# A change to a kernel

A Trainium2 kernel in raw Bass. Each change is traced through the code before it is run; then its result is given, and at the end why.

## The inputs

From the reference program:

~~~python
D_MODEL = 1024
BATCH = 1
SEQ = 256
DEPTH = 2
CHUNK = 64
GDN_HEADS = 4
GDN_DK = 128
GDN_DV = 128
CONV_WIDTH = 4
SWA_HEADS = 8
SWA_KV_HEADS = 2
SWA_DH = 64
SWA_WINDOW = 128
SWA_ROT_DIM = SWA_DH // 4
ROPE_THETA = 500000.0
RET_HEADS = 4
RET_DK = 256
RET_DV = 512
RET_THETA = 10000.0
FFN_DENSE = 2816
N_EXPERTS = 8
TOP_K = 2
FFN_EXPERT = 3584
ALPHA = (2.0 * DEPTH) ** 0.25
BETA = (8.0 * DEPTH) ** -0.25
LN_EPS = 1e-5
NORM_EPS = 1e-6
MASK_VALUE = -1e30
A_QK = GDN_HEADS * GDN_DK
A_V = GDN_HEADS * GDN_DV
B_Q = SWA_HEADS * SWA_DH
B_KV = SWA_KV_HEADS * SWA_DH
EVEN_WIDTHS = (2 * A_QK + A_V, A_V, GDN_HEADS, GDN_HEADS, B_Q, B_KV, B_KV)
EVEN_PROJ = 2 * A_QK + 2 * A_V + 2 * GDN_HEADS + B_Q + 2 * B_KV
D_MIX_EVEN = A_V + B_Q
RET_QK = RET_HEADS * RET_DK
RET_V = RET_HEADS * RET_DV
ODD_WIDTHS = (RET_QK, RET_QK, RET_V, RET_V)
ODD_PROJ = 2 * RET_QK + 2 * RET_V
kernel_name = "hybrid_gdn_swa_retention_moe_block"
~~~

The reference program's inputs, by name, type and shape:

~~~text
x: float32 [1, 256, 1024]
c: float32 [1, 1024]
positions: int32 [1, 256]
cond_w: float32 [2, 1024, 6144]
cond_b: float32 [2, 6144]
ln_w: float32 [2, 2, 1024]
ln_b: float32 [2, 2, 1024]
ev_w_in: float32 [1, 1024, 2824]
ev_conv_w: float32 [1, 4, 1536]
ev_a_log: float32 [1, 4]
ev_dt_bias: float32 [1, 4]
ev_gdn_norm_w: float32 [1, 128]
ev_sinks: float32 [1, 8]
ev_w_out: float32 [1, 1024, 1024]
ffn_w_up: float32 [1, 1024, 5632]
ffn_w_down: float32 [1, 2816, 1024]
od_w_in: float32 [1, 1024, 6144]
od_gn_w: float32 [1, 2048]
od_w_out: float32 [1, 2048, 1024]
moe_w_router: float32 [1, 1024, 8]
moe_b_router: float32 [1, 8]
moe_w_up: float32 [1, 8, 1024, 7168]
moe_w_down: float32 [1, 8, 3584, 1024]
~~~

## The kernel

This version passes the check below. Parts that the changes do not touch are left out, as marked.

~~~python
from contextlib import ExitStack
import numpy as np
import concourse.bass as bass
from concourse import mybir
ALU = mybir.AluOpType
ACT = mybir.ActivationFunctionType
AX = mybir.AxisListType
F32 = mybir.dt.float32
F32R = mybir.dt.float32r
I32 = mybir.dt.int32
P = 128
D = 1024
SEQ = 256
NT = SEQ // P
KC = D // P
CHUNK = 64
GH, GD = 4, 128
NTH = NT * GH
CONV_W = 4
QKV = 3 * GH * GD
# ... lines 21 to 23 left out
SROT = SD // 8
RH, RK, RV = 4, 256, 512
FFN = 2816
NE = 8
FFE = 3584
UNIT = 4096
RING = 3
PIECE = UNIT // 2
PART = UNIT // 4
BUFS = 3
ARENA = 25344
# ... lines 35 to 45 left out
NFREQ = RK // 2 + SROT
# ... lines 47 to 78 left out
    at, count, turn = {}, [0] * 8, 0
    def use(*key):
        nonlocal turn
        at[key] = (turn % 8, count[turn % 8])
# ... lines 83 to 89 left out
DOWN_COND = {0: 5, 2: 6, 3: 7}
OD_COND = {0: 8, 1: 9, 2: 10, 3: 11}
# ... lines 92 to 110 left out
def pe_order():
# ... lines 112 to 132 left out
    o += [("hT", 1, i) for i in (2, 3, 0, 1)]
    o += [("ev_out", u, t) for u in range(2) for t in range(NT)]
    o += [("hT", 2, i) for i in range(4)]
# ... lines 136 to 156 stand in the diff
    return o
N_UP = FFE // 256
N_DOWN = FFE // P // 4
N_UNITS = N_UP + N_DOWN
MAX_OVER = 2 * SEQ // (P + 1)
N_ITEMS = NE + MAX_OVER
def item_plan():
    at, count = {}, [0] * 8
    def use(bank, *key):
        at[key] = (bank, count[bank])
# ... lines 167 to 181 left out
class Steps:
    def __init__(self, eng, sem):
        self.eng, self.sem, self.n, self.base = eng, sem, 0, None
    def do(self, ins):
        ins.then_inc(self.sem, 1)
        self.n += 1
        return self.n
    def wait(self, n=None):
        n = self.n if n is None else n
        self.eng.wait_ge(self.sem, n if self.base is None else self.base + n)
    def then(self, ins):
        self.do(ins)
        self.wait()
SEMS = (
    "consts_in x_in c_in convw_in abw_in gates_in sinks_in bias_in gdnw_in ln_in gnw_in ret_in router_in late_in "
    "c_act pads_zero angle_ready trig_ready cond_acc h_ready gate_in gate_exp conv_done q_act k_act v_act squared "
# ... lines 198 to 204 stand in the diff
          ev_gdn_norm_w, ev_sinks, ev_w_out, ffn_w_up, ffn_w_down, od_w_in, od_gn_w, od_w_out,
          moe_w_router, moe_b_router, moe_w_up, moe_w_down, consts, out):
# ... lines 207 to 212 left out
    with ExitStack() as ctx:
        def sb(name, shape, dt=F32):
            return ctx.enter_context(nc.sbuf_tensor(name, shape, dt))
        S = {n: ctx.enter_context(nc.semaphore(n)) for n in SEMS}
# ... lines 217 to 220 left out
        ring = sb("ring", [P, RING * UNIT])
        xs = sb("xs", [P, NT, D])
        hs = sb("hs", [P, NT, D])
        mod = sb("mod", [P, 6 * D])
# ... lines 225 to 231 left out
        ident, ones = cpart["ident"], cpart["ones"]
# ... lines 233 to 235 left out
        def overlay(at, *specs):
            made = []
            with ExitStack() as place:
                if at:
                    place.enter_context(nc.sbuf_tensor(f"before_{specs[0][0]}", [P, at], F32))
                for name, shape, dt in specs:
                    made.append(place.enter_context(nc.sbuf_tensor(name, shape, dt)))
            return made
        W_AT, LO_AT, OWN_AT, TRIG_AT = 2 * D, 2 * D + 2 * BUFS * PART, 4 * D + 2 * BUFS * PART, ARENA - 2 * NT * NFREQ
        hT_hi, w_part, hT_lo = overlay(0, ("hT_hi", [P, KC, SEQ], F32R), ("w_part", [P, BUFS, 2, PART], F32R),
# ... lines 246 to 254 stand in the diff
            at = [0]
            def take(*dims):
# ... lines 257 to 266 left out
        def over_all(a, n):
            return a.unsqueeze(1).broadcast_to([P, n, a.shape[-1]])
# ... lines 269 to 286 left out
        X, Y = th(norm[:, 0:1024]), th(norm[:, 1024:2048])
# ... lines 288 to 305 left out
        sin_t, cos_t = trig[:, 0], trig[:, 1]
# ... lines 307 to 311 left out
        ab_w = tiny(KC, 8)
        gdnw = tiny(P)
        bias_rows = tiny(P)
        cT, eps_n, eps_ln = tiny(KC), tiny(1), tiny(1)
# ... lines 316 to 320 left out
        stats, aggr, rstd = tiny(NT, 2, 6), tiny(NT, 2), tiny(NT)
# ... lines 322 to 325 left out
        ret_d, gnw, r_qk, r_qT = low(RH, 2 * P), low(2, RV), low(NT, 2, RK), low(4, SEQ)
        r_s, r_y = low(3 * P), low(NT, RV)
        r_v = hs[:, :, :].rearrange("p t n -> p (t n)").rearrange("p (a t n) -> p a t n", a=2, t=NT)
        r_g = ln[:, :, :].rearrange("p t n -> p (t n)").rearrange("p (a t n) -> p a t n", a=2, t=NT)
        masks = carver(cst[:, 2 * P:])
        r_tmp = [masks(2, P) for _ in range(4)]
# ... lines 332 to 334 left out
        p_tok, pw_tok = er(NT, P), er(NT, P)
        pwT = mod[:, 4096:4096 + SEQ].rearrange("p (t s) -> p t s", t=NT)
        ye = acc
        ysum = arena[:, 0:W_AT].rearrange("p (t n) -> p t n", t=NT)
        strict, iota = mt(P), mt(P)
        late = mod[:, 0:2 * P]
        rw, rb = mt(KC, NE), mt(NE)
        logit, eq1, eq2, key_, l2 = (mt(NT, NE) for _ in range(5))
        m1, m2, i1, i2, e12, w1, w2 = (mt(NT) for _ in range(7))
        table, pick = mt(6, 2 * NE), mt(6, 2 * NE)
        picked, code, hot, item_no, cnt, over, rank_o = (mt(6), mt(2 * NE), mt(2 * NE), mt(1), mt(NE), mt(NE), mt(NE))
        over_hot, over_id = mt(3, NE), mt(3)
        TWO_PARTS = ("ffn_up", "od_qk")
        units, landed, last_in, before = {}, [0] * RING, [None] * RING, {}
# ... lines 349 to 405 left out
        def to_fill(pe, *key):
            b, n = fills[key]
            if n:
                pe.wait_ge(bank_free[b], n)
            return banks[b], bank_full[b]
        def filled(eng, *key):
            b, n = fills[key]
            eng.wait_ge(bank_full[b], n + 1)
            return banks[b], bank_free[b]
        def taken(eng, *key):
            b, n = fills[key]
            eng.wait_ge(bank_free[b], n + 1)
# ... lines 418 to 428 left out
        def slot_landed(eng, it, a):
            slot, n = a % RING, a // RING
            eng.wait_ge(weights_in[slot], it * (32 * SLOT_USES) + (landed[slot] + 32 * n + 32))
            return ring[:, slot * UNIT:(slot + 1) * UNIT]
        def split(eng, sem, it, n):
            eng.wait_ge(S[sem], it * (2 * N_UNITS) + ({"w_hi": N_PARTS, "w_lo": n_low["w_lo"]}[sem] + n))
# ... lines 435 to 528 left out
        def _(pe):
# ... lines 530 to 538 left out
            def cond(l, u):
                i = cond_n[0]
                cond_n[0] += 1
                bank, full = to_fill(pe, "cond", l, u)
                pe.wait_ge(S["cond_acc"], i + 1)
                mm(bank[:], ones, acc[:, i % 2], start=True, stop=True).then_inc(full, 1)
            def three(bank, lhs, rhs, start, stop):
                mm(bank, lhs[0], rhs[1], start=start, stop=False)
                mm(bank, lhs[1], rhs[0], start=False, stop=False)
                return mm(bank, lhs[0], rhs[0], start=False, stop=stop)
# ... lines 549 to 559 left out
            def part(*key):
                sem, count = low_mark[key]
                pe.wait_ge(S[sem], count)
                return [part_buffer(key, i) for i in range(2)]
            def project(key, stage, n=512):
                for j in range(4):
                    w = part(*key, j)
                    if j == 0:
                        outs = [to_fill(pe, *key, t) for t in range(NT)]
                    for t in range(NT):
                        taken(pe, "hT", stage, j // 2 * 2 + t)
                        bank, full = outs[t]
                        for k in range(2):
                            kk = 2 * j + k
                            last = three(bank[:, 0:n], [a[:, kk, t * P:(t + 1) * P] for a in (hT_hi, hT_lo)],
                                         [a[:, k] for a in w], kk == 0, kk == KC - 1)
                        if j == 3:
# ... lines 577 to 597 stand in the diff
                    w = part("ev_in", u, j)
# ... lines 599 to 605 left out
                    if j < 3:
                        last.then_inc(S["piece_used"], 1)
# ... lines 608 to 756 left out
            turn(1, lambda half, t: taken(pe, "pv", t) if half else pe.wait_ge(S["mix_ready"], t + 1), (2, 3, 0, 1))
# ... lines 758 to 766 stand in the diff
                        ch = 4 * i + j
# ... lines 768 to 772 left out
                        if j < parts - 1:
# ... lines 774 to 781 stand in the diff
                bank, full = to_fill(pe, "ffn_T", u)
                for j in range(2):
                    for t in range(NT):
                        last = nc.tensor.transpose(bank[:, (2 * j + t) * P:(2 * j + t + 1) * P],
                                                   ff_a[:, u % 2, t, j * P:(j + 1) * P], ident)
                last.then_inc(full, 1)
            for u in range(FFN // 256):
                project(("ffn_up", u), 2)
                if u - 1 in UP_COND:
# ... lines 791 to 852 stand in the diff
            bank, full = to_fill(pe, "rank")
            mask = [table[:, 2 + t, 0:NE] for t in range(NT)]
# ... lines 855 to 858 left out
            mm(bank[:, 2 * NE:3 * NE], ones, mask[1], start=False, stop=True).then_inc(full, 1)
            def gather(fill):
# ... lines 861 to 939 left out
        def _(act):
# ... lines 941 to 952 left out
            def cond(l, u):
                if l == 1:
                    if u < 10:
                        act.wait_ge(S["h_ready"], 8)
                    else:
                        act.wait_ge(S["ln_done"], 4)
                bank, free = filled(act, "cond", l, u)
                scale = 1.0 if u // 2 in (1, 4) else 0.0
                f(mod[:, 512 * u:512 * u + 512], bank[:], ACT.Copy, bias=scale).then_inc(free, 1)
            def copy(key, to, view=None, func=ACT.Copy, scale=1.0):
                bank, free = filled(act, *key)
                src = bank[:] if view is None else view(bank)
                f(to, src, func, scale=scale).then_inc(free, 1)
            def turned(stage, order=(0, 1, 2, 3)):
                for i in order:
                    half, t = i // 2, i % 2
                    bank, _ = filled(act, "hT", stage, i)
                    f(hT_hi[:, 4 * half:4 * half + 4, t * P:(t + 1) * P], bank[:].rearrange("p (k s) -> p k s", k=4),
                      ACT.Copy).then_inc(S["turn_hi"], 1)
            at = [0]
            def split_to(end):
                for key in split_order[at[0]:end]:
                    n = part_no[key]
                    if n >= BUFS:
                        part_read(act, split_order[n - BUFS])
                    f(part_buffer(key, 0), slot_part(act, key), ACT.Copy).then_inc(S["w_hi"], 1)
                at[0] = max(at[0], end)
            def split_ahead(*key):
                split_to(parts_ahead(key))
            heads = lambda b: b[:].rearrange("p (h j) -> p h j", h=GH)
# ... lines 983 to 988 stand in the diff
            split_to(BUFS)
# ... lines 990 to 1064 left out
            def deviations(var_ready, done, first, eps):
                for t in range(NT):
                    act.wait_ge(S[var_ready], first + t + 1)
                    f(rstd[:, t:t + 1], aggr[:, t, 1:2], ACT.Sqrt, bias=eps).then_inc(S[done], 1)
# ... lines 1069 to 1074 left out
            def ffn_turned(u):
                bank, _ = filled(act, "ffn_T", u)
                f(ffT_hi[:, 2 * u:2 * u + 2], bank[:].rearrange("p (j s) -> p j s", j=2), ACT.Copy) \
                    .then_inc(S["rows_hi"], 1)
            for u in range(FFN // 256):
                split_ahead("ffn_up", u)
                for t in range(NT):
                    if u >= 2:
                        taken(act, "ffn_up", u - 2, t)
                    bank, _ = filled(act, "ffn_up", u, t)
                    f(ff_s[:, u % 2, t], bank[:, 0:256], ACT.Silu).then_inc(S["ffn_silu"], 1)
                if u - 1 in UP_COND:
# ... lines 1087 to 1125 stand in the diff
            f(e12, e12, ACT.Exp).then_inc(S["route_exp"], 1)
            for half in range(2):
                bank, _ = filled(act, "gather", half)
                f(heT_hi[:, 4 * half:4 * half + 4], heads(bank), ACT.Copy).then_inc(S["tok_hi"], 1)
            def item(it, late=0):
                def take(key, to, view, func=ACT.Copy):
                    bank, free = item_filled(act, it, *key)
                    f(to, view(bank), func).then_inc(free, 1)
# ... lines 1134 to 1143 left out
                for u in range(N_UNITS):
                    if 1 <= u <= N_UP:
                        item_taken(act, it, "up", (u - 3) % N_UP, ago=int(u < 3))
                        bank, _ = item_filled(act, it, "up", u - 1)
                        f(e_s[:, (u - 1) % 2], bank[:, 0:256], ACT.Silu).then_inc(S["e_silu"], 1)
# ... lines 1149 to 1152 left out
                    if 1 <= u <= N_UP:
                        bank, _ = item_filled(act, it, "act_T", u - 1)
                        f(eT_hi[:, 2 * u - 2:2 * u], bank[:, 0:256].rearrange("p (j s) -> p j s", j=2),
                          ACT.Copy).then_inc(S["act_hi"], 1)
                    if u == N_UP + 1:
                        for half in range(2):
                            bank, _ = item_filled(act, it, "gather", half)
# ... lines 1160 to 1168 stand in the diff
            deviations("resid_var", "resid_rstd", 3 * NT, eps_ln)
        @block.vector
        def _(dve):
            V = Steps(dve, S["dve_step"])
            tt, ts, stt = nc.vector.tensor_tensor, nc.vector.tensor_scalar, nc.vector.scalar_tensor_tensor
            quad = lambda a, t: a[:, GH * t:GH * t + GH]
            heads = lambda b: b[:].rearrange("p (h j) -> p h j", h=GH)
# ... lines 1176 to 1229 left out
            def turned(stage, order=(0, 1, 2, 3)):
                for n, i in enumerate(order):
# ... lines 1232 to 1234 left out
                    to = (slice(None), slice(4 * half, 4 * half + 4), slice(t * P, (t + 1) * P))
                    tt(hT_lo[to], bank[:].rearrange("p (k s) -> p k s", k=4), hT_hi[to].bitcast(F32),
                       ALU.subtract).then_inc(free, 1)
            at = [0]
            def split_to(end):
                for key in split_order[at[0]:end]:
                    if low_mark[key][0] != "w_lo":
                        continue
                    dve.wait_ge(S["w_hi"], part_no[key] + 1)
                    tt(part_buffer(key, 1), slot_part(dve, key), part_buffer(key, 0).bitcast(F32),
                       ALU.subtract).then_inc(S["w_lo"], 1)
# ... lines 1246 to 1251 stand in the diff
                bank, free = filled(dve, *key)
                dve.wait_ge(S["rows_hi"], rows_n[0])
                hi, lo = to
                tt(lo, view(bank), hi.bitcast(F32), ALU.subtract).then_inc(free, 1)
# ... lines 1256 to 1268 left out
            def layer_norm(stage):
# ... lines 1270 to 1273 left out
                for t in range(NT):
                    V.wait()
                    nc.vector.bn_aggr(aggr[:, t], stats[:, t]).then_inc(S["resid_var"], 1)
                dve.wait_ge(S["ln_in"], 32 * (stage + 1))
                for t in range(NT):
                    dve.wait_ge(S["resid_rstd"], NT * stage + t + 1)
                    V.then(nc.vector.reciprocal(rstd[:, t:t + 1], rstd[:, t:t + 1]))
                    V.then(ts(hs[:, t], hs[:, t], aggr[:, t, 0:1], rstd[:, t:t + 1], ALU.subtract, ALU.mult))
# ... lines 1282 to 1287 stand in the diff
            modulate(0, 0)
            turned(0)
# ... lines 1290 to 1484 left out
            def ffn_turned(u):
                rows_turned(("ffn_T", u), [a[:, 2 * u:2 * u + 2] for a in (ffT_hi, ffT_lo)],
                            lambda b: b[:].rearrange("p (j s) -> p j s", j=2))
            for u in range(FFN // 256):
# ... lines 1489 to 1494 left out
                    tt(ff_a[:, u % 2, t], ff_s[:, u % 2, t], bank[:, 256:512], ALU.mult).then_inc(free, 1)
                if u in UP_COND:
# ... lines 1497 to 1505 stand in the diff
                for half in range(2):
                    residual(0, 5, ("ffn_down", t, half), t, half)
# ... lines 1508 to 1567 stand in the diff
            taken(dve, "router")
            iota8 = over_all(iota[:, 0:NE], NT)
# ... lines 1570 to 1577 left out
            tt(e12, m2, m1, ALU.subtract).then_inc(S["route_in"], 1)
# ... lines 1579 to 1592 left out
            V.do(nc.vector.tensor_copy(table[:, 0:2, 0:NE], places))
# ... lines 1594 to 1606 stand in the diff
                V.then(ts(over_hot[:, i], code[:, NE:], float(NE + i), None, ALU.is_equal))
                V.do(tt(over_hot[:, i], over_hot[:, i], iota[:, 0:NE], ALU.mult))
            V.wait()
# ... lines 1610 to 1642 stand in the diff
                    bank, free = item_filled(dve, it, "back", i)
                    to = ysum[:, i // 2, 512 * (i % 2):512 * (i % 2) + 512]
                    tt(to, to, bank[:], ALU.add).then_inc(free, 1)
            def item(it, late=0):
# ... lines 1647 to 1651 left out
                for u in range(N_UNITS):
# ... lines 1653 to 1664 left out
                    if 1 <= u <= N_UP:
                        dve.wait_ge(S["act_hi"], it * N_UP + u)
                        bank, free = item_filled(dve, it, "act_T", u - 1)
                        to = slice(2 * u - 2, 2 * u)
                        tt(eT_lo[:, to], bank[:, 0:256].rearrange("p (j s) -> p j s", j=2),
                           eT_hi[:, to].bitcast(F32), ALU.subtract).then_inc(free, 1)
# ... lines 1671 to 1685 stand in the diff
            add_back(dve.value_load(over_int[0:1, 3:4], min_val=0, max_val=MAX_OVER) + NE)
# ... lines 1687 to 1693 left out
        def _(pool):
# ... lines 1695 to 1721 left out
            def split_to(*key):
                end = parts_ahead(key)
                for k in split_order[at[0]:end]:
                    if low_mark[k][0] == "w_lo_pool":
                        pool.wait_ge(S["w_hi"], part_no[k] + 1)
                        tt(part_buffer(k, 1), slot_part(pool, k), part_buffer(k, 0).bitcast(F32),
                           ALU.subtract).then_inc(S["w_lo_pool"], 1)
                at[0] = end
# ... lines 1730 to 1750 left out
            for h in range(RH):
                pool.wait_ge(S["gnw_in"], 16 * min(h + 2, RH))
                split_to("od_g", h)
                for t in range(NT):
                    taken(pool, "od_g", h, t)
                    tt(r_g[:, h % 2, t], r_g[:, h % 2, t], gnw[:, h % 2], ALU.mult).then_inc(S["od_gate"], 1)
                if h + 2 < RH:
                    pool.wait_ge(S["od_gate"], NT * h + NT)
                    load_gnw(h + 2)
                if h == 0:
                    pool.wait_ge(S["h_ready"], 12)
# ... lines 1762 to 1773 stand in the diff
def kernel(**inputs):
# ... lines 1775 to 1785 left out
~~~

## The check

Each version is built for the chip and then run in the instruction-level simulator with its race detector on. The run must end, and the outputs must be finite and agree with the reference within bounds. A version can fail by a data race, a semaphore race, a deadlock, NaN or inf, wrong values, a read of memory that it has not written, or a refusal by the build. The simulator fills memory that was never written with NaN and refuses most reads of bytes that still belong to an earlier tile.

## Change 1, to the kernel above

~~~diff
--- before.py
+++ after.py
@@ -136,21 +136,18 @@
     for u in range(FFN // 256):
         o += [("ffn_up", u, t) for t in range(NT)] + ([("cond", 1, UP_COND[u - 1])] if u - 1 in UP_COND else [])
         o += [("ffn_T", u - 1)] if u else []
-    o += [("ffn_T", FFN // 256 - 1)]
-    o += [("ffn_down", t, h) for t in range(NT) for h in range(2)] + [("cond", 1, u) for u in DOWN_COND.values()]
+    o += [("ffn_down", t, h) for t in range(NT) for h in range(2)] + [("ffn_T", FFN // 256 - 1)] + [("cond", 1, u) for u in DOWN_COND.values()]
     o += [("hT", 3, i) for i in range(4)]
-    for h in range(RH + 1):
-        if h < RH:
-            o += [("od_qk", h, t) for t in range(NT)]
+    for h in range(RH):
+        o += [("od_qk", h, t) for t in range(NT)]
         if h:
-            o += [("cond", 1, OD_COND[h - 1])]
-            o += [("ret_y", h - 1, t) for t in range(NT)]
-        if h < RH:
-            o += [("od_v", h, t) for t in range(NT)] + [("ret_T", h, t) for t in range(NT)]
-            o += [("od_g", h, t) for t in range(NT)] + [("ret_s", h)]
+            o += [("cond", 1, OD_COND[h - 1])] + [("ret_y", h - 1, t) for t in range(NT)]
+        o += [("od_v", h, t) for t in range(NT)] + [("ret_T", h, t) for t in range(NT)]
+        o += [("od_g", h, t) for t in range(NT)] + [("ret_s", h)]
         if h:
             o += [("ret_yT", h - 1, t) for t in range(NT)]
-    o += [("od_out", t, h) for t in range(NT) for h in range(2)]
+    o += [("cond", 1, OD_COND[RH - 1])] + [("od_out", t, i) for t in range(NT) for i in range(2)]
+    o += [("ret_y", RH - 1, t) for t in range(NT)] + [("ret_yT", RH - 1, t) for t in range(NT)]
     o += [("hT", 4, i) for i in range(4)]
     o += [("router",), ("rank",)]
     o += [("gather", 0), ("gather", 1)]
@@ -198,7 +195,7 @@
     "qk_norm rope_done k_raw g_rhs b_rhs exp_row dec_exp e_col q_dec level_mask y0_ready score_sub sink_sub "
     "prob_exp sink_exp v_first ssq_ready o_rstd z_w mix_ready resid_var resid_rstd ln_done ffn_silu down_units "
     "od_rope od_gate ret_var ret_rstd ret_y route_in route_exp rank_in over_ready p_ready e_silu w_hi w_lo w_lo_pool "
-    "turn_hi rows_hi piece_used act_hi tok_hi back_zero out_done "
+    "turn_hi rows_hi nw_hi nw_lo zeroed piece_used act_hi tok_hi back_zero out_done "
     "dve_step last_step"
 ).split()
 def trunk(nc, x, c, positions, cond_w, cond_b, ln_w, ln_b, ev_w_in, ev_conv_w, ev_a_log, ev_dt_bias,
@@ -246,9 +243,10 @@
                                        ("hT_lo", [P, KC, SEQ], F32R))
         ffT_hi, ffT_lo = overlay(OWN_AT, ("ffT_hi", [P, FFN // P, SEQ], F32R), ("ffT_lo", [P, FFN // P, SEQ], F32R))
         yT_hi, yT_lo = overlay(OWN_AT, ("yT_hi", [P, RH * RV // P, SEQ], F32R), ("yT_lo", [P, RH * RV // P, SEQ], F32R))
-        w_hi, w_lo, eT_hi, eT_lo, heT_hi, heT_lo = overlay(
-            W_AT, *((n, [P, 3, PIECE], F32R) for n in ("w_hi", "w_lo")),
-            *((n, [P, FFE // P, P], F32R) for n in ("eT_hi", "eT_lo")), *((n, [P, KC, P], F32R) for n in ("heT_hi", "heT_lo")))
+        w_hi, eT_hi, w_lo, eT_lo, heT_hi, heT_lo = overlay(
+            W_AT, *((n + i, [P, *dims], F32R) for i in ("_hi", "_lo") for n, dims in (("w", (3, PIECE)), ("eT", (FFE // P, P)))),
+            *((n, [P, KC, P], F32R) for n in ("heT_hi", "heT_lo")))
+        nw_hi, nw_lo = overlay(TRIG_AT - 2 * KC * NE, *((n, [P, KC, NE], F32R) for n in ("nw_hi", "nw_lo")))
         MOE_AT = W_AT + 6 * PIECE + 2 * FFE + 2 * D
         arena = sb("arena", [P, ARENA])
         def carver(region):
@@ -577,21 +575,20 @@
                             last.then_inc(full, 1)
                     if j < 3:
                         last.then_inc(S["piece_used"], 1)
-            def narrow(region, t, w, start=True, stop=True):
+            def narrow(region, t):
                 for k in range(KC):
-                    for a in (hT_lo, hT_hi):
-                        last = mm(region, a[:, k, t * P:(t + 1) * P].bitcast(F32), w[:, k],
-                                  start=(k == 0 and a is hT_lo), stop=(k == KC - 1 and a is hT_hi))
+                    last = three(region, [a[:, k, t * P:(t + 1) * P] for a in (hT_hi, hT_lo)],
+                                 (nw_hi[:, k], nw_lo[:, k]), k == 0, k == KC - 1)
                 return last
             for u in FIRST_COND:
                 cond(0, u)
             turn(0, h_ready(0))
-            pe.wait_ge(S["abw_in"], 16)
+            pe.wait_ge(S["nw_lo"], 1)
             for t in range(NT):
                 for half in range(2):
                     taken(pe, "hT", 0, 2 * half + t)
                 bank, full = to_fill(pe, "ab", t)
-                narrow(bank[:, 0:8], t, ab_w).then_inc(full, 1)
+                narrow(bank[:, 0:8], t).then_inc(full, 1)
             for u, c_ in ((0, 4), (1, 5), (2, None)):
                 outs = [to_fill(pe, "ev_in", u, i) for i in range(4)]
                 for j in range(4):
@@ -758,9 +755,10 @@
             project(("ev_out", 0), 1)
             project(("ev_out", 1), 1)
             turn(2, h_ready(1))
-            def down(kind, lhs, n_units, n_chunks):
+            def down(kind, lhs, n_units, n_chunks, between):
                 outs = {(t, h): to_fill(pe, kind, t, h) for t in range(NT) for h in range(2)}
                 for i in range(n_units):
+                    between(i)
                     parts = unit_parts((kind, i))
                     for j in range(parts):
                         w = part(kind, i, j)
@@ -774,8 +772,6 @@
                             last.then_inc(S["piece_used"], 1)
                         elif i < n_units - 1:
                             last.then_inc(S["down_units"], 1)
-                    if kind == "ffn_down" and i - 1 in DOWN_COND:
-                        cond(1, DOWN_COND[i - 1])
             def ffn_turn(u):
                 for t in range(NT):
                     taken(pe, "ffn_up", u, t)
@@ -791,62 +787,71 @@
                     cond(1, UP_COND[u - 1])
                 if u:
                     ffn_turn(u - 1)
-            ffn_turn(FFN // 256 - 1)
-            for u in range(FFN // 256):
-                taken(pe, "ffn_T", u)
-            down("ffn_down", (ffT_hi, ffT_lo), 6, FFN // P)
+            def ffn_between(i):
+                if i == 1:
+                    ffn_turn(FFN // 256 - 1)
+                if i > 1 and i - 2 in DOWN_COND:
+                    cond(1, DOWN_COND[i - 2])
+                taken(pe, "ffn_T", min(2 * i + 1, FFN // 256 - 1))
+            down("ffn_down", (ffT_hi, ffT_lo), 6, FFN // P, ffn_between)
             turn(3, h_ready(2))
-            for h in range(RH + 1):
-                if h < RH:
-                    project(("od_qk", h), 3)
+            def weighted_values(g):
+                taken(pe, "ret_s", g)
+                for t in range(NT):
+                    taken(pe, "od_v", g, t)
+                for t in range(NT):
+                    bank, full = to_fill(pe, "ret_y", g, t)
+                    for j in range(t + 1):
+                        b0 = (0, P, 2 * P)[t + j]
+                        last = mm(bank[:], r_s[:, b0:b0 + P], r_v[:, g % 2, j], start=(j == 0), stop=(j == t))
+                    last.then_inc(full, 1)
+            def turn_rows(g):
+                for t in range(NT):
+                    pe.wait_ge(S["ret_y"], 2 * g + t + 1)
+                    bank, full = to_fill(pe, "ret_yT", g, t)
+                    for a in range(4):
+                        last = nc.tensor.transpose(bank[:, a * P:(a + 1) * P], r_y[:, t, a * P:(a + 1) * P], ident)
+                    last.then_inc(full, 1)
+            for h in range(RH):
+                project(("od_qk", h), 3)
                 if h:
                     cond(1, OD_COND[h - 1])
-                    g = h - 1
-                    taken(pe, "ret_s", g)
-                    for t in range(NT):
-                        taken(pe, "od_v", g, t)
-                    for t in range(NT):
-                        bank, full = to_fill(pe, "ret_y", g, t)
-                        for j in range(t + 1):
-                            b0 = (0, P, 2 * P)[t + j]
-                            last = mm(bank[:], r_s[:, b0:b0 + P], r_v[:, g % 2, j], start=(j == 0), stop=(j == t))
-                        last.then_inc(full, 1)
-                if h < RH:
-                    project(("od_v", h), 3)
-                    for t in range(NT):
-                        pe.wait_ge(S["od_rope"], 2 * h + t + 1)
-                        bank, full = to_fill(pe, "ret_T", h, t)
-                        for a in range(4):
-                            last = nc.tensor.transpose(bank[:, a * P:(a + 1) * P],
-                                                       r_qk[:, t, a // 2, (a % 2) * P:(a % 2 + 1) * P], ident)
-                        last.then_inc(full, 1)
-                    project(("od_g", h), 3)
-                    for t in range(NT):
-                        taken(pe, "ret_T", h, t)
-                    bank, full = to_fill(pe, "ret_s", h)
-                    for j, q0 in ((0, 0), (1, P)):
-                        for a in range(2):
-                            last = mm(bank[:, j * SEQ:j * SEQ + SEQ - q0], r_qT[:, 2 + a, j * P:(j + 1) * P],
-                                      r_qT[:, a, q0:SEQ], start=(a == 0), stop=(a == 1))
+                    weighted_values(h - 1)
+                project(("od_v", h), 3)
+                for t in range(NT):
+                    pe.wait_ge(S["od_rope"], 2 * h + t + 1)
+                    bank, full = to_fill(pe, "ret_T", h, t)
+                    for a in range(4):
+                        last = nc.tensor.transpose(bank[:, a * P:(a + 1) * P],
+                                                   r_qk[:, t, a // 2, (a % 2) * P:(a % 2 + 1) * P], ident)
                     last.then_inc(full, 1)
+                project(("od_g", h), 3)
+                for t in range(NT):
+                    taken(pe, "ret_T", h, t)
+                bank, full = to_fill(pe, "ret_s", h)
+                for j, q0 in ((0, 0), (1, P)):
+                    for a in range(2):
+                        last = mm(bank[:, j * SEQ:j * SEQ + SEQ - q0], r_qT[:, 2 + a, j * P:(j + 1) * P],
+                                  r_qT[:, a, q0:SEQ], start=(a == 0), stop=(a == 1))
+                last.then_inc(full, 1)
                 if h:
-                    for t in range(NT):
-                        pe.wait_ge(S["ret_y"], 2 * g + t + 1)
-                        bank, full = to_fill(pe, "ret_yT", g, t)
-                        for a in range(4):
-                            last = nc.tensor.transpose(bank[:, a * P:(a + 1) * P], r_y[:, t, a * P:(a + 1) * P], ident)
-                        last.then_inc(full, 1)
-            for h in range(RH):
-                for t in range(NT):
-                    taken(pe, "ret_yT", h, t)
-            down("od_out", (yT_hi, yT_lo), 4, RH * RV // P)
+                    turn_rows(h - 1)
+            cond(1, OD_COND[RH - 1])
+            def od_between(i):
+                if i == 1:
+                    weighted_values(RH - 1)
+                if i == 2:
+                    turn_rows(RH - 1)
+                for t in range(NT):
+                    taken(pe, "ret_yT", i, t)
+            down("od_out", (yT_hi, yT_lo), 4, RH * RV // P, od_between)
             turn(4, h_ready(3))
-            pe.wait_ge(S["router_in"], 32)
+            pe.wait_ge(S["nw_lo"], 2)
             for i in range(4):
                 taken(pe, "hT", 4, i)
             bank, full = to_fill(pe, "router")
             for t in range(NT):
-                last = narrow(bank[:, t * NE:(t + 1) * NE], t, rw)
+                last = narrow(bank[:, t * NE:(t + 1) * NE], t)
             last.then_inc(full, 1)
             pe.wait_ge(S["late_in"], 16)
             pe.wait_ge(S["rank_in"], 1)
@@ -983,6 +988,8 @@
             for i in range(2):
                 act.wait_ge(S["angle_ready"], i + 1)
                 f(trig[:, i], ang[i], ACT.Sin).then_inc(S["trig_ready"], 1)
+            act.wait_ge(S["abw_in"], 16)
+            f(nw_hi[:], ab_w, ACT.Copy).then_inc(S["nw_hi"], 1)
             for u in FIRST_COND:
                 cond(0, u)
             turned(0)
@@ -1087,39 +1094,50 @@
                     cond(1, UP_COND[u - 1])
                 if u:
                     ffn_turned(u - 1)
-            ffn_turned(FFN // 256 - 1)
             for i in range(6):
+                if i > 1 and i - 2 in DOWN_COND:
+                    cond(1, DOWN_COND[i - 2])
                 split_ahead("ffn_down", i)
-                if i - 1 in DOWN_COND:
-                    cond(1, DOWN_COND[i - 1])
+                if i == 0:
+                    ffn_turned(FFN // 256 - 1)
             deviations("resid_var", "resid_rstd", NT, eps_ln)
             turned(3)
-            for h in range(RH + 1):
-                if h < RH:
-                    split_ahead("od_qk", h)
+            def turned_rows(g):
+                for t in range(NT):
+                    bank, _ = filled(act, "ret_yT", g, t)
+                    f(yT_hi[:, 4 * g:4 * g + 4, t * P:(t + 1) * P], heads(bank), ACT.Copy).then_inc(S["rows_hi"], 1)
+            for h in range(RH):
+                split_ahead("od_qk", h)
                 if h:
                     cond(1, OD_COND[h - 1])
                     deviations("ret_var", "ret_rstd", NT * (h - 1), eps_n)
-                if h < RH:
-                    split_ahead("od_v", h)
-                    for t in range(NT):
-                        if h >= 2:
-                            filled(act, "ret_y", h - 2, NT - 1)
-                        copy(("od_v", h, t), r_v[:, h % 2, t])
-                    for t in range(NT):
-                        copy(("ret_T", h, t), r_qT[:, :, t * P:(t + 1) * P], heads)
-                    split_ahead("od_g", h)
-                    for t in range(NT):
-                        if h >= 2:
-                            act.wait_ge(S["ret_y"], 2 * (h - 2) + NT)
-                        copy(("od_g", h, t), r_g[:, h % 2, t], func=ACT.Silu)
+                split_ahead("od_v", h)
+                for t in range(NT):
+                    if h >= 2:
+                        filled(act, "ret_y", h - 2, NT - 1)
+                    copy(("od_v", h, t), r_v[:, h % 2, t])
+                for t in range(NT):
+                    copy(("ret_T", h, t), r_qT[:, :, t * P:(t + 1) * P], heads)
+                split_ahead("od_g", h)
+                for t in range(NT):
+                    if h >= 2:
+                        act.wait_ge(S["ret_y"], 2 * (h - 2) + NT)
+                    copy(("od_g", h, t), r_g[:, h % 2, t], func=ACT.Silu)
                 if h:
-                    for t in range(NT):
-                        bank, _ = filled(act, "ret_yT", h - 1, t)
-                        f(yT_hi[:, 4 * (h - 1):4 * h, t * P:(t + 1) * P], heads(bank), ACT.Copy) \
-                            .then_inc(S["rows_hi"], 1)
+                    turned_rows(h - 1)
+            cond(1, OD_COND[RH - 1])
             for i in range(4):
                 split_ahead("od_out", i)
+                if i == 0:
+                    deviations("ret_var", "ret_rstd", NT * (RH - 1), eps_n)
+                if i == 1:
+                    turned_rows(RH - 1)
+            act.wait_ge(S["router_in"], 32)
+            f(nw_hi[:], rw, ACT.Copy).then_inc(S["nw_hi"], 1)
+            filled(act, "od_out", 1, 1)
+            w = slot_landed(act, 0, 0)
+            for half in range(2):
+                f(w_hi[:, half], w[:, half * PIECE:(half + 1) * PIECE], ACT.Copy).then_inc(S["w_hi"], 1)
             deviations("resid_var", "resid_rstd", 2 * NT, eps_ln)
             turned(4)
             act.wait_ge(S["route_in"], 1)
@@ -1160,9 +1178,6 @@
                             f(heT_hi[:, 4 * half:4 * half + 4], heads(bank), ACT.Copy).then_inc(S["tok_hi"], 1)
                 for h in range(2):
                     take(("down", h), ye[:, h], lambda b: b[:])
-            w = slot_landed(act, 0, 0)
-            for half in range(2):
-                f(w_hi[:, half], w[:, half * PIECE:(half + 1) * PIECE], ACT.Copy).then_inc(S["w_hi"], 1)
             with act.Fori(0, NE) as it:
                 item(it)
             over_loop(act, lambda it: item(it, 1))
@@ -1246,6 +1261,10 @@
                 at[0] = max(at[0], end)
             def split_ahead(*key):
                 split_to(parts_ahead(key))
+            def rest(it, n, slot, buf):
+                split(dve, "w_hi", it, n + 1)
+                at = ring[:, slot * UNIT + (n % 2) * PIECE:slot * UNIT + (n % 2 + 1) * PIECE]
+                tt(w_lo[:, buf], at, w_hi[:, buf].bitcast(F32), ALU.subtract).then_inc(S["w_lo"], 1)
             rows_n = [0]
             def rows_turned(key, to, view):
                 rows_n[0] += 1
@@ -1282,6 +1301,10 @@
                     V.then(tt(hs[:, t], hs[:, t], ln[:, 0], ALU.mult))
                     tt(xs[:, t], hs[:, t], ln[:, 1], ALU.add).then_inc(S["ln_done"], 1)
                 dve.wait_ge(S["ln_done"], NT * stage + NT)
+            def narrow_lo(w, n):
+                dve.wait_ge(S["nw_hi"], n)
+                tt(nw_lo[:], w, nw_hi[:].bitcast(F32), ALU.subtract).then_inc(S["nw_lo"], 1)
+            narrow_lo(ab_w, 1)
             for u in FIRST_COND:
                 cond(0, u)
             dve.wait_ge(S["x_in"], 16)
@@ -1497,9 +1520,10 @@
                     cond(1, UP_COND[u])
                 if u:
                     ffn_turned(u - 1)
-            ffn_turned(FFN // 256 - 1)
             for i in range(6):
                 split_ahead("ffn_down", i)
+                if i == 0:
+                    ffn_turned(FFN // 256 - 1)
                 if i in DOWN_COND:
                     cond(1, DOWN_COND[i])
             for t in range(NT):
@@ -1508,60 +1532,70 @@
             layer_norm(1)
             modulate(1, 0)
             turned(3)
-            for h in range(RH + 1):
-                if h < RH:
-                    split_ahead("od_qk", h)
-                    for t in range(NT):
-                        bank, free = filled(dve, "od_qk", h, t)
-                        x1, x2 = (bank[:].rearrange("p (a n) -> p a n", a=2)[:, :, i * P:(i + 1) * P] for i in range(2))
-                        tabs = [over_all(a[:, t, 0:P], 2) for a in (cos_t, sin_t)]
-                        if NT * h + t:
-                            dve.wait_ge(S["od_rope"], NT * h + t)
-                        V.do(tt(r_tmp[0], x1, tabs[0], ALU.mult))
-                        V.do(tt(r_tmp[1], x2, tabs[1], ALU.mult))
-                        V.do(tt(r_tmp[2], x2, tabs[0], ALU.mult))
-                        tt(r_tmp[3], x1, tabs[1], ALU.mult).then_inc(free, 1)
-                        taken(dve, "od_qk", h, t)
-                        if h:
-                            filled(dve, "ret_T", h - 1, t)
-                        V.do(tt(r_qk[:, t, :, 0:P], r_tmp[0], r_tmp[1], ALU.subtract))
-                        tt(r_qk[:, t, :, P:2 * P], r_tmp[2], r_tmp[3], ALU.add).then_inc(S["od_rope"], 1)
+            def rotate(h):
+                for t in range(NT):
+                    bank, free = filled(dve, "od_qk", h, t)
+                    x1, x2 = (bank[:].rearrange("p (a n) -> p a n", a=2)[:, :, i * P:(i + 1) * P] for i in range(2))
+                    tabs = [over_all(a[:, t, 0:P], 2) for a in (cos_t, sin_t)]
+                    if NT * h + t:
+                        dve.wait_ge(S["od_rope"], NT * h + t)
+                    V.do(tt(r_tmp[0], x1, tabs[0], ALU.mult))
+                    V.do(tt(r_tmp[1], x2, tabs[1], ALU.mult))
+                    V.do(tt(r_tmp[2], x2, tabs[0], ALU.mult))
+                    tt(r_tmp[3], x1, tabs[1], ALU.mult).then_inc(free, 1)
+                    taken(dve, "od_qk", h, t)
+                    if h:
+                        filled(dve, "ret_T", h - 1, t)
+                    V.do(tt(r_qk[:, t, :, 0:P], r_tmp[0], r_tmp[1], ALU.subtract))
+                    tt(r_qk[:, t, :, P:2 * P], r_tmp[2], r_tmp[3], ALU.add).then_inc(S["od_rope"], 1)
+            def head_norm(g):
+                for t in range(NT):
+                    bank, _ = filled(dve, "ret_y", g, t)
+                    V.then(nc.vector.bn_stats(stats[:, t, 0], bank[:]))
+                    nc.vector.bn_aggr(aggr[:, t], stats[:, t, 0]).then_inc(S["ret_var"], 1)
+                for t in range(NT):
+                    dve.wait_ge(S["ret_rstd"], NT * g + t + 1)
+                    V.then(nc.vector.reciprocal(rstd[:, t:t + 1], rstd[:, t:t + 1]))
+                    if g:
+                        filled(dve, "ret_yT", g - 1, t)
+                    bank, free = filled(dve, "ret_y", g, t)
+                    ts(r_y[:, t], bank[:], aggr[:, t, 0:1], rstd[:, t:t + 1], ALU.subtract, ALU.mult).then_inc(free, 1)
+                    taken(dve, "ret_y", g, t)
+                    dve.wait_ge(S["od_gate"], NT * g + t + 1)
+                    tt(r_y[:, t], r_y[:, t], r_g[:, g % 2, t], ALU.mult).then_inc(S["ret_y"], 1)
+            def turned_rows(g):
+                for t in range(NT):
+                    to = (slice(None), slice(4 * g, 4 * g + 4), slice(t * P, (t + 1) * P))
+                    rows_turned(("ret_yT", g, t), (yT_hi[to], yT_lo[to]), heads)
+            dve.wait_ge(S["ret_in"], 16)
+            for h in range(RH):
+                split_ahead("od_qk", h)
+                rotate(h)
                 if h:
-                    g = h - 1
-                    for t in range(NT):
-                        bank, _ = filled(dve, "ret_y", g, t)
-                        V.then(nc.vector.bn_stats(stats[:, t, 0], bank[:]))
-                        nc.vector.bn_aggr(aggr[:, t], stats[:, t, 0]).then_inc(S["ret_var"], 1)
-                    for t in range(NT):
-                        dve.wait_ge(S["ret_rstd"], NT * g + t + 1)
-                        V.then(nc.vector.reciprocal(rstd[:, t:t + 1], rstd[:, t:t + 1]))
-                        if g:
-                            filled(dve, "ret_yT", g - 1, t)
-                        bank, free = filled(dve, "ret_y", g, t)
-                        ts(r_y[:, t], bank[:], aggr[:, t, 0:1], rstd[:, t:t + 1], ALU.subtract, ALU.mult).then_inc(free, 1)
-                        taken(dve, "ret_y", g, t)
-                        dve.wait_ge(S["od_gate"], NT * g + t + 1)
-                        tt(r_y[:, t], r_y[:, t], r_g[:, g % 2, t], ALU.mult).then_inc(S["ret_y"], 1)
-                if h < RH:
-                    split_ahead("od_v", h)
-                    split_ahead("od_g", h)
-                    cond(1, OD_COND[h])
-                    dve.wait_ge(S["ret_in"], 16)
-                    bank, free = filled(dve, "ret_s", h)
-                    V.do(tt(r_s[:, 0:2 * P], bank[:, 0:2 * P], ret_d[:, h], ALU.mult))
-                    tt(r_s[:, 2 * P:3 * P], bank[:, 2 * P:3 * P], ret_d[:, h, 0:P], ALU.mult).then_inc(free, 1)
+                    head_norm(h - 1)
+                split_ahead("od_v", h)
+                split_ahead("od_g", h)
+                cond(1, OD_COND[h])
+                bank, free = filled(dve, "ret_s", h)
+                V.do(tt(r_s[:, 0:2 * P], bank[:, 0:2 * P], ret_d[:, h], ALU.mult))
+                tt(r_s[:, 2 * P:3 * P], bank[:, 2 * P:3 * P], ret_d[:, h, 0:P], ALU.mult).then_inc(free, 1)
                 if h:
-                    for t in range(NT):
-                        to = (slice(None), slice(4 * (h - 1), 4 * h), slice(t * P, (t + 1) * P))
-                        rows_turned(("ret_yT", h - 1, t), (yT_hi[to], yT_lo[to]), heads)
+                    turned_rows(h - 1)
             for i in range(4):
                 split_ahead("od_out", i)
+                if i == 0:
+                    head_norm(RH - 1)
+                if i == 1:
+                    turned_rows(RH - 1)
             for t in range(NT):
                 for half in range(2):
                     residual(1, 2, ("od_out", t, half), t, half)
             layer_norm(2)
             modulate(1, 3)
+            narrow_lo(rw, 2)
             turned(4)
+            for n in range(2):
+                rest(0, n, 0, n)
             dve.wait_ge(S["late_in"], 16)
             bank, free = filled(dve, "router")
             tt(logit, bank[:, 0:NT * NE].rearrange("p (t e) -> p t e", t=NT), over_all(rb, NT), ALU.add).then_inc(free, 1)
@@ -1594,13 +1628,37 @@
             V.do(ts(table[:, 0:2, NE:], places, -float(P), None, ALU.add))
             nc.vector.tensor_copy(cnt, bank[:, NT * NE:NT * NE + NE]).then_inc(free, 1)
             taken(dve, "rank")
+            V.do(nc.vector.memset(item_no, 0.0))
+            V.do(nc.vector.tensor_copy(code[:, 0:NE], iota[:, 0:NE]))
+            V.then(nc.vector.memset(code[:, NE:], -1.0))
+            def build():
+                V.then(ts(hot, code, item_no, None, ALU.is_equal))
+                V.do(ts(item_no, item_no, 1.0, None, ALU.add))
+                V.then(tt(pick, table, over_all(hot, 6), ALU.mult))
+                V.then(nc.vector.tensor_reduce(picked, pick, AX.X, ALU.add))
+                for t in range(NT):
+                    V.do(ts(p_tok[:, t], iota, picked[:, t:t + 1], picked[:, 2 + t:3 + t], ALU.is_equal, ALU.mult))
+                for t in range(NT):
+                    last = ts(pw_tok[:, t], iota, picked[:, t:t + 1], picked[:, 4 + t:5 + t], ALU.is_equal, ALU.mult)
+                    if t < NT - 1:
+                        V.do(last)
+                last.then_inc(S["p_ready"], 1)
+            def tokens_lo(half, bank_free_, count):
+                bank, free = bank_free_
+                dve.wait_ge(S["tok_hi"], count)
+                to = slice(4 * half, 4 * half + 4)
+                tt(heT_lo[:, to], heads(bank), heT_hi[:, to].bitcast(F32), ALU.subtract).then_inc(free, 1)
+            BUILD_STEPS = 7
+            n0 = V.n
+            build()
+            assert V.n - n0 == BUILD_STEPS
+            V.wait()
             V.then(ts(over, cnt, float(P), None, ALU.is_gt))
             src, dst = over, rank_o
             for d in (1, 2, 4):
                 V.do(nc.vector.tensor_copy(dst[:, 0:d], src[:, 0:d]))
                 V.then(tt(dst[:, d:], src[:, d:], src[:, 0:NE - d], ALU.add))
                 src, dst = dst, (cnt if dst is rank_o else rank_o)
-            V.do(nc.vector.tensor_copy(code[:, 0:NE], iota[:, 0:NE]))
             V.then(stt(code[:, NE:], src, float(NE), over, ALU.add, ALU.mult))
             V.then(ts(code[:, NE:], code[:, NE:], -1.0, None, ALU.add))
             for i in range(MAX_OVER):
@@ -1610,33 +1668,9 @@
             V.do(nc.vector.tensor_copy(over_int[0:1, 3:4], src[0:1, NE - 1:NE]))
             V.then(nc.vector.tensor_reduce(over_id, over_hot, AX.X, ALU.add))
             nc.vector.tensor_copy(over_int[0:1, 0:3], over_id[0:1, :]).then_inc(S["over_ready"], 1)
-            V.do(nc.vector.memset(item_no, 0.0))
-            for t in range(NT):
-                V.do(nc.vector.memset(ysum[:, t], 0.0))
-            nc.vector.memset(pwT, 0.0).then_inc(S["back_zero"], 1)
-            nc.vector.memset(ye[:], 0.0).then_inc(S["back_zero"], 1)
-            V.wait()
-            def build():
-                V.then(ts(hot, code, item_no, None, ALU.is_equal))
-                V.do(ts(item_no, item_no, 1.0, None, ALU.add))
-                V.then(tt(pick, table, over_all(hot, 6), ALU.mult))
-                V.then(nc.vector.tensor_reduce(picked, pick, AX.X, ALU.add))
-                for t in range(NT):
-                    V.do(ts(p_tok[:, t], iota, picked[:, t:t + 1], picked[:, 2 + t:3 + t], ALU.is_equal, ALU.mult))
-                for t in range(NT):
-                    last = ts(pw_tok[:, t], iota, picked[:, t:t + 1], picked[:, 4 + t:5 + t], ALU.is_equal, ALU.mult)
-                    if t < NT - 1:
-                        V.do(last)
-                last.then_inc(S["p_ready"], 1)
-            BUILD_STEPS = 7
-            n0 = V.n
-            build()
-            assert V.n - n0 == BUILD_STEPS
+            for half in range(2):
+                tokens_lo(half, filled(dve, "gather", half), 1 + half)
             steps_before = V.n
-            def rest(it, n, slot, buf):
-                split(dve, "w_hi", it, n + 1)
-                at = ring[:, slot * UNIT + (n % 2) * PIECE:slot * UNIT + (n % 2 + 1) * PIECE]
-                tt(w_lo[:, buf], at, w_hi[:, buf].bitcast(F32), ALU.subtract).then_inc(S["w_lo"], 1)
             def add_back(it):
                 for i in range(4):
                     item_taken(dve, it, "back", i, ago=1)
@@ -1671,15 +1705,7 @@
                     if u == N_UP + 1:
                         for half in range(2):
                             tokens_lo(half, item_filled(dve, it, "gather", half), it * 2 + (3 + half))
-            def tokens_lo(half, bank_free_, count):
-                bank, free = bank_free_
-                dve.wait_ge(S["tok_hi"], count)
-                to = slice(4 * half, 4 * half + 4)
-                tt(heT_lo[:, to], heads(bank), heT_hi[:, to].bitcast(F32), ALU.subtract).then_inc(free, 1)
-            for half in range(2):
-                tokens_lo(half, filled(dve, "gather", half), 1 + half)
-            for n in range(2):
-                rest(0, n, 0, n)
+            dve.wait_ge(S["zeroed"], NT)
             with dve.Fori(0, NE) as it:
                 item(it)
             over_loop(dve, lambda it: item(it, 1))
@@ -1762,12 +1788,18 @@
                     pool.dma_start(late, consts[:, N_FIRST:N_FIRST + 2 * P]).then_inc(S["late_in"], 16)
                     pool.dma_start(rw, moe_w_router[0].rearrange("(k p) e -> p k e", p=P)).then_inc(S["router_in"], 16)
                     pool.dma_start(rb, moe_b_router.broadcast_to([P, NE])).then_inc(S["router_in"], 16)
-            split_to("od_out", 0)
+            split_to("od_out", 1)
             pool.wait_ge(S["ret_y"], 2 * RH)
             load_ln(2)
             split_to("od_out", 3)
             pool.wait_ge(S["ln_done"], 3 * NT)
             load_ln(3)
+            filled(pool, "hT", 4, 3)
+            nc.gpsimd.memset(pwT, 0.0).then_inc(S["back_zero"], 1)
+            nc.gpsimd.memset(ye[:], 0.0).then_inc(S["back_zero"], 1)
+            filled(pool, "router")
+            for t in range(NT):
+                nc.gpsimd.memset(ysum[:, t], 0.0).then_inc(S["zeroed"], 1)
 _INS = ["x", "c", "positions", "cond_w", "cond_b", "ln_w", "ln_b", "ev_w_in", "ev_conv_w", "ev_a_log", "ev_dt_bias",
         "ev_gdn_norm_w", "ev_sinks", "ev_w_out", "ffn_w_up", "ffn_w_down", "od_w_in", "od_gn_w", "od_w_out",
         "moe_w_router", "moe_b_router", "moe_w_up", "moe_w_down"]
~~~

### Trace

1. The hunks, in order.
 - `pe_order`: `ffn_down` precedes the last `ffn_T`. `od_out` precedes the last `ret_y` and `ret_yT`. `cond` 11 stays just ahead of them.
 - `SEMS`: adds `nw_hi`, `nw_lo`, `zeroed`.
 - Overlays: reordered to `w_hi, eT_hi, w_lo, eT_lo`. New `nw_hi`, `nw_lo` sit below `TRIG_AT`.
 - PE: `narrow` uses `three`. `down` takes `between`. The last head's work moves inside `od_out`.
 - ACT: writes `nw_hi` twice, moves `ffn_turned(10)`, and fills the first expert `w_hi` before `turned(4)`.
 - DVE: `narrow_lo`, early `rest`, `ret_in` wait moved up, `build` before the overflow scan, zeroing removed.
 - Pool: splits through `od_out` 1 earlier. It takes over the memsets of `pwT`, `ye` and `ysum`.

2. Does the planned bank order match what PE issues? `down` opens four `ffn_down` banks, and `between(1)` fills `ffn_T` 10. Conds 5, 6 and 7 follow at i = 2, 4 and 5, from `i - 2 in DOWN_COND`. The plan reads the same. For od, `cond` 11 is turn 0, `od_out` turns 1–4, `ret_y` 5–6, `ret_yT` 7 and 8, so the last returns to the cond's bank. No open accumulator bank is reused. The set of fills is unchanged, so `hT 4`, router, rank and the gathers keep their turns and totals.

3. FFN data. Unit i reads chunks 4i to 4i+3, made by `ffn_T` 2i and 2i+1. `taken(pe, "ffn_T", min(2 * i + 1, 10))` gives 1, 3, 5, 7, 9, 10. The last unit has chunks 20 and 21, which are `ffn_T` 10. DVE frees these in its program order, and each low half waits `rows_hi`, so both halves of earlier chunks exist.

4. Could the FFN move form a cycle? ACT at i = 0 runs `split_ahead("ffn_down", 0)` and then waits for `ffn_T` 10. PE fills that at `between(1)`, after unit 0, whose pieces ACT, DVE and Pool supply. Lookahead reuse can only ask for reads PE makes in unit 0. DVE also splits unit 0 first. ACT's cond 5 at i = 2 matches PE's `between(2)`, while DVE prepares its `acc` at i = 0. Cond 7's sums at DVE i = 3 need cond 5's matmul, which PE issues before unit 2. No cycle appears.

5. Retention tail. PE finishes unit 0 and runs `weighted_values(3)`. It needs `ret_s` 3 freed, `r_v[:, 1]` written, and banks of turns 5 and 6, last held by `ret_s` 3 and `ret_yT` 2; DVE frees both in the h = 3 trip. DVE, after splitting unit 0, runs `head_norm(3)`. ACT runs its `deviations` at i = 0. Pool's `od_gate` reached 8 before its `od_out` splits.

6. Unit 1 then needs its pieces. ACT and DVE split it before `turned_rows(3)`, and Pool's `split_to("od_out", 1)` now precedes the `ret_y` wait. PE `between(2)` runs `turn_rows(3)` on `ret_y` 7 and 8. `between(3)` takes `ret_yT` 3, so unit 3 reads finished rows. The second `ret_yT` bank was freed by ACT's copy of cond 11, issued before `od_out`. This tail makes progress.

7. Aliases there. `r_v` lives in `hs`; `residual` writes `hs` only after `od_out` is full, which PE completes after `weighted_values(3)`, its matmuls finishing in program order by the Trainium skill's TensorE page. `r_g` lives in `ln`; `load_ln(2)` still waits `ret_y` 8.

8. Overlay arithmetic, in floats. `W_AT` = 2048, and `w_part` is 6144 long, so 2048–8192. `w_hi` is also 3×2048, exactly that range. `hT_lo` is 8192–10240. `eT_hi` is 8192–11776, `w_lo` 11776–17920, `eT_lo` to 21504, `heT_hi` to 22528, `heT_lo` to 23552 = `MOE_AT`. `yT_hi`/`yT_lo` cover 10240–18432.

9. Does early `w_hi` overwrite pieces PE still reads? `filled(act, "od_out", 1, 1)` waits for the last output group, after every read of `w_part` and `yT`. `rest(0, n, 0, n)` writes 11776–15872 after `w_hi`; that is old `yT`, dead by the same wait. `turned(4)` writes `hT_lo` at 8192–10240, now clear of `w_lo`. In the former order `w_lo` would have begun at 8192 and hit it; the reorder closes that. `slot_landed(act, 0, 0)` guards the ring; the load's own conditions are left out.

10. `nw` placement. NFREQ = 128 + 8, so `TRIG_AT` = 25344 − 544 = 24800, and `nw` takes 24672–24800, 64 floats each. FFN tiles end at 21504 plus working tiles. Retention tiles taken from 18432 would end near 23936, but their base is left out, as is the even-layer layout. `p_tok` may overlap; `build` writes it after rank, hence after the router's matmuls.

11. `nw` ordering. First use: `abw_in` → `nw_hi` 1 → DVE `nw_lo` 1 → PE. Could ACT's preceding `angle_ready` wait close a cycle with DVE's early `narrow_lo(ab_w, 1)`? The lines between it and `turned(0)` hold conds and `modulate`, and ACT already required the angles before its conds, so they come earlier or from elsewhere. Second use: `router_in` 32 → `nw_hi` 2 → `nw_lo` 2 → PE. `rb` has lost PE's wait but DVE inherits 32 through `nw_hi`. Shapes are [128, 8, 8] and fit `ab_w` and `rw`. Three products keep all but the low-by-low term, as the other projections do.

12. Pool memsets. `pwT` is mod 4096–4352, part of the scale that `modulate(1, 3)` reads; `filled(pool, "hT", 4, 3)` follows PE's wait on the modulated rows. `ye` is `acc`, last read by cond 11, earlier on PE. `ysum` is 0–2048, `hT_hi`; `filled(pool, "router")` follows its last read. All are SBUF, legal for GpSimd. `back_zero` still gets two increments in the same order, and DVE waits `zeroed` 2 before its loop, covering the reads in `add_back`.

13. `build` before the scan. `code[:, NE:]` is set to −1, so item 0 matches only expert 0. `V.then` covers the table, `item_no` and code. Steps count 1+1+1+1+2+1 = 7, matching the assertion. `V.wait()` precedes rewriting `code`, whose reader `hot` has completed. `steps_before` is taken after all these steps. `tokens_lo` waits gather and `tok_hi`, neither of which needs DVE's loop.

14. The `ret_in` wait moves ahead of `od_qk` 0. Would its load depend on rotated heads? The issuing lines are left out; nothing printed makes it do so.

15. Weighing: no printed line yields a race, cycle or stale read. The riskiest new access is the early `w_hi`/`w_lo` write over `w_part` and `yT`, closed by `filled(act, "od_out", 1, 1)`. Residual risk is in the unseen `nw` neighbours and the `ret_in` issuer. The forecast is a pass.

Verdict before the run: it passes the check (chance of passing: 76 in 100).

### Result

The version passed the check.

## Why change 1 passed

A near version failed with a data race:

~~~text
RaceCondition: Single-core race (core 0)
WRITE(mod) without proper synchronization with prior op READ(mod) which is DVE instruction #851, but this WRITE is only synchronized with DVE instructions through #849.
Prior Instruction I-9642 : DVE TensorTensor out=[dt.float32@hs_set+1024:[[2048, 128], [1, 512]]] in=[dt.float32@xs_set+1024:[[2048, 128], [1, 512]], dt.float32@mod_set+4096:[[6144, 128], [1, 512]]] op=AluOpType.mult  update:S[dve_step]++1
Current Instruction I-10863 :  PL Memset out=[dt.float32@mod_set+4096:[[6144, 128], [1, 256]]] mode=Const constant=0  update:S[back_zero]++1
~~~

From that version to this one:

~~~diff
--- before.py
+++ after.py
@@ -1795,6 +1795,6 @@
             pool.wait_ge(S["ln_done"], 3 * NT)
             load_ln(3)
+            filled(pool, "hT", 4, 3)
             nc.gpsimd.memset(pwT, 0.0).then_inc(S["back_zero"], 1)
-            filled(pool, "hT", 4, 3)
             nc.gpsimd.memset(ye[:], 0.0).then_inc(S["back_zero"], 1)
             filled(pool, "router")
~~~

The change takes `memset(pwT, 0.0)` from DVE to Pool. `pwT` is `mod[:, 4096:4352]`, inside the scale columns that `modulate(1, 3)` still reads. Before the change, the memset stood on DVE after `taken(dve, "rank")`, a chain that runs through PE's router and so after the modulated rows.

On Pool, `pool.wait_ge(S["ln_done"], 3 * NT)` covers only the layer norm, which precedes `modulate(1, 3)` on DVE. What keeps the order is `filled(pool, "hT", 4, 3)`: PE transposes those rows in `turn(4, h_ready(3))`, which by its argument's name waits until they are modulated, so that bank being full implies that DVE's reads have finished.

In the near version the same line stands after the `pwT` memset. Its message shows the result: DVE instruction #851, a multiply reading `mod_set+4096` for 512 columns, against Pool's memset of 256 columns from the same offset, ordered only through DVE #849. That #849 is the `ln_done` increment and #851 the `modulate(1, 3)` multiply is likely; the message names neither function. The rule is the message's: a write by one engine must be synchronized with another engine's prior read of the same bytes. The architecture page agrees, since engines run in parallel and order only through semaphores. The near version was not run on a chip.

The trace in hindsight. The forecast was right. Step 12 decided it: it put `pwT` at 4096–4352 inside the scale that `modulate(1, 3)` reads and closed it with `filled(pool, "hT", 4, 3)`, the line the near version moves. Recounted: units 8 and 9 at 512 columns give a scale from 4096; the overlay ends at 23552; `nw` takes 24672–24800; `build` has 7 steps. Step 15 named another access as the riskiest. Steps 9, 10, 11 and 14 left doubts on lines not printed (the ring load, the neighbours of `nw`, the angles, the `ret_in` issuer); the pass settles them for the simulator only.

To carry over. When a memset of a reused buffer moves to another engine, find the last reader of those bytes and check that the wait standing before the memset covers that reader, not merely an earlier stage on the reader's engine.
